# A change to a kernel

A Trainium2 kernel in raw Bass. Each change is traced through the code before it is run; then its result is given, and at the end why.

## The inputs

From the reference program:

~~~python
D_MODEL = 1024
BATCH = 1
SEQ = 1024
DEPTH = 1
GRID_W = 64
CTX_LEN = 256
HY_WIDTH = D_MODEL // 4
NA_HEAD_DIM = 64
NA_WIDTH = D_MODEL // 2
NA_HEADS = NA_WIDTH // NA_HEAD_DIM
LRU_WIDTH = D_MODEL // 4
LRU_BLOCKS = 4
MIX_WIDTH = HY_WIDTH + NA_WIDTH + LRU_WIDTH
IN_WIDTH = 3 * HY_WIDTH + 3 * NA_WIDTH + 2 * LRU_WIDTH
HY_ORDER = 2
HY_SHORT_CONV = 3
HY_BANDS = 16
HY_EMB = 2 * HY_BANDS + 1
HY_FILTER_HIDDEN = 64
HY_FAST_DECAY = 0.3
HY_SLOW_DECAY = 1.5
HY_DECAY_TARGET = 1e-2
NA_WIN_ROWS = 8
NA_WIN_COLS = 16
NA_COL_BLOCK = 16
NA_KEY_COLS = 32
LRU_CONV = 4
LRU_C = 8.0
D_FF = -(-8 * D_MODEL // (3 * 256)) * 256
RMS_EPS = 1e-6
NEG_INF = -1e30
kernel_name = 'hybrid_hyena_natten_rglru_diffusion_block'
~~~

The reference program's inputs, by name, type and shape:

~~~text
x: float32 [1, 1024, 1024]
c: float32 [1, 1024]
ctx: float32 [1, 256, 1024]
c_ctx: float32 [1024]
ada_w: float32 [1, 1024, 6144]
ada_b: float32 [1, 6144]
g_mix_pre: float32 [1, 1024]
g_mix_post: float32 [1, 1024]
g_ffn_pre: float32 [1, 1024]
g_ffn_post: float32 [1, 1024]
w_in: float32 [1, 1024, 2816]
w_out: float32 [1, 1024, 1024]
hy_conv_w: float32 [1, 3, 768]
hy_conv_b: float32 [1, 768]
hy_f_w1: float32 [1, 33, 64]
hy_f_b1: float32 [1, 64]
hy_f_w2: float32 [1, 64, 64]
hy_f_b2: float32 [1, 64]
hy_f_w3: float32 [1, 64, 1024]
hy_f_freq: float32 [1, 2, 64]
hy_bias: float32 [1, 2, 256]
na_rpb: float32 [1, 8, 15, 31]
lru_conv_w: float32 [1, 4, 256]
lru_conv_b: float32 [1, 256]
lru_wa: float32 [1, 2, 4, 64, 64]
lru_ba: float32 [1, 2, 256]
lru_wi: float32 [1, 2, 4, 64, 64]
lru_bi: float32 [1, 2, 256]
lru_lam: float32 [1, 2, 256]
ffn_w_gu: float32 [1, 1024, 5632]
ffn_w_down: float32 [1, 2816, 1024]
~~~

## The kernel

This version passes the check below. Parts that the changes do not touch are left out, as marked.

~~~python
import math
from contextlib import ExitStack
import numpy as np
import concourse.bass as bass
from concourse import mybir
F32 = mybir.dt.float32
F32R = mybir.dt.float32r
ALU = mybir.AluOpType
ACT = mybir.ActivationFunctionType
AX = mybir.AxisListType.X
ds = bass.ds
P = 128
D = 1024
SEQ = 1024
CTX = 256
KT = D // P
# ... lines 17 to 19 left out
HY = D // 4
# ... lines 21 to 31 left out
J_CTX, J_LAT, J_OUT, J_FFN = 0, 10, 54, 70
E_OUT, E_GU = 54, 70
RAD = 8
GRP = P // RAD
GU_JOBS, DOWN_JOBS = 2 * FT, 24
LRU_AFTER = (1, 3, 5, 7)
JOBS = J_FFN + 2 * (GU_JOBS + DOWN_JOBS)
def host_tables():
    t = np.arange(SEQ)
    i = np.arange(P)
    ang = np.pi * ((i[:, None] * (2 * i[None, :] + 1)) % 512) / 256
    c1 = np.stack([np.cos(ang), -np.sin(ang)], 1)
    mf = np.zeros((GRP, P, P))
    for g in range(P):
        q, G = g // GRP, g % GRP
        for j in range(RAD):
            f, sign = (g + 256 * j, 1.0) if j < 4 else (255 - g + 256 * (j - 4), -1.0)
            for b in range(RAD):
                psi = np.pi * ((b * (2 * f + 1)) % 4096) / 2048
                zre, zim, row = q * 16 + b, q * 16 + 8 + b, q * RAD + j
# ... lines 52 to 57 stand in the diff
    ang = np.float32(2 * math.pi) * tt[:, None] * bands[None, :]
    z = np.concatenate([tt[:, None], np.cos(ang), np.sin(ang)], 1).astype(np.float32).T
    deltas = np.abs(np.linspace(math.log(1e-2) / 0.3, math.log(1e-2) / 1.5, HY, dtype=np.float32))
    decay = np.exp(-tt[:, None] * deltas[None, :]).astype(np.float32)
    sel = np.zeros((32, GRID_W, GRID_W), np.float32)
    q = np.arange(GRID_W)
    start = np.clip(q - WIN_C // 2, 0, GRID_W - WIN_C)
    for kc in range(GRID_W):
        for qc in range(GRID_W):
            if start[qc] <= kc < start[qc] + WIN_C:
                sel[kc - qc + WIN_C - 1, kc, qc] = 1.0
            else:
                sel[31, kc, qc] = 1.0
    sel = np.concatenate([sel, sel], 2).reshape(32, GRID_W * P)
# ... lines 72 to 77 stand in the diff
        "ones": np.ones((P, P), np.float32),
    }
def units():
    out = []
    for r in range(0, ROWS, 2):
        k0 = min(max(r - WIN_R // 2, 0), ROWS - WIN_R)
        k1 = min(max(r + 1 - WIN_R // 2, 0), ROWS - WIN_R) + WIN_R
        if k1 - k0 > WIN_R:
            out.append((r, k0, k1 - k0, 14))
        else:
            out.append((r, k0, k1 - k0, k0 - r + 7 - 1))
    return out
UNITS = units()
def program(nc, A, out):
    ctx = ExitStack()
    with ctx:
        base = 16512
        def at(name, off, shape, dt=F32):
            return nc.alloc_sbuf_tensor_at(name, [P] + list(shape), dt, offset=base + off)
        def sem(name):
            return ctx.enter_context(nc.semaphore(name))
        P_HY, P_Q, P_KV, P_XG, H_, S_, SM = 24576, 49152, 65536, 116736, 124928, 157696, 206848
        arena = nc.alloc_sbuf_tensor("arena", [P, 212832 // 4], F32)
        raw = at("raw", 0, [2, D])
        w_hi = at("w_hi", 8192, [2, D], F32R)
        w_lo = at("w_lo", 16384, [2, D], F32R)
# ... lines 104 to 112 left out
        kacc = at("kacc", 106496, [D])
# ... lines 114 to 116 left out
        kabs = at("kabs", 16384, [2, D])
# ... lines 118 to 124 left out
        w3s = at("w3s", H_ + 20480, [D])
# ... lines 126 to 130 left out
        mprod = at("mprod", S_ + 4096, [D])
        macc = at("macc", S_ + 8192, [2, 2, P])
        ada0 = at("ada0", S_ + 12288, [4, D])
        dec = at("dec", S_ + 40960, [KT, HY])
        xin = at("xin", S_ + 32768, [2, D])
        xmod = at("xmod", S_ + 40960, [2, D])
        hb2_hi = at("hb2_hi", S_, [KT, HALF], F32R)
        hb2_lo = at("hb2_lo", S_ + 16384, [KT, HALF], F32R)
        xstat = at("xstat", S_ + 28672, [2, D])
        xsqr = at("xsqr", S_ + 36864, [D])
# ... lines 141 to 144 left out
        conv = at("conv", H_ + 24576, [2, SEQ])
        mf_t, ms_t, mi_t = at("mf_t", 0, [GRP, P]), at("ms_t", 8192, [GRP, P]), at("mi_t", 16384, [GRP, P])
        kspec = at("kspec", S_, [GRP, 2, HY])
        zt = at("zt", S_ + 32768, [GRP, HY])
        wt = at("wt", P_HY, [2 * RAD, HY])
        yb = at("yb", P_HY + 16384, [2, HY])
        wst = at("wst", P_HY + 18432, [3, HY])
        hyb = at("hyb", P_HY + 21504, [2, HY])
        hy0 = P_KV + 8 * 5120
        zs = at("zs", hy0, [4, 2, HY])
        prod = at("prod", hy0, [2, 2, HY])
        c1_t, c1i_t = at("c1_t", hy0 + 8192, [2, P]), at("c1i_t", hy0 + 9216, [2, P])
        zh = at("zh", H_ + 24576, [4, 2, HY])
        mix_hy = at("mix_hy", P_HY, [2, SEQ])
        bias = at("bias", H_, [HEADS, 23, GRID_W])
        A0 = H_ + 47104
        selt = at("selt", A0, [GRID_W, P])
        pr = at("pr", A0, [2, 832])
        pT = at("pT", A0 + 6656, [2, 7, P])
        qh, ql = at("qh", A0 + 13824, [SEQ], F32R), at("ql", A0 + 17920, [SEQ], F32R)
# ... lines 165 to 172 stand in the diff
        ada1 = at("ada1", P_HY + 14336, [2, D])
        x1 = at("x1", S_, [KT, SEQ])
        yo = [at("yo0", P_KV, [KT, HALF]), at("yo1", P_KV + 16384, [KT, HALF])]
        xr2 = at("xr2", P_HY + 8192, [4, D])
        yd = at("yd", S_ + 32768, [KT, HALF])
        hb3_hi = at("hb3_hi", S_ + 32768, [KT, HALF], F32R)
        hb3_lo = at("hb3_lo", P_KV + 32768, [KT, HALF], F32R)
        ysq = at("ysq", S_ + 2048, [HALF])
        yacc = at("yacc", S_ + 6144, [HALF])
        x1sq = at("x1sq", H_ + 16384, [KT, HALF])
        ost = at("ost", S_ + 32768, [4, D])
        a_hi = at("a_hi", P_HY, [FT, HALF], F32R)
        a_lo = at("a_lo", P_HY + 45056, [FT, HALF], F32R)
        F0 = P_HY + 90112
        g_t = at("g_t", F0, [HALF])
        sq = at("sq", F0, [2, HALF])
        a_f = at("a_f", F0 + 4096, [HALF])
        rstd = at("rstd", F0 + 6144, [HALF])
        nrm = at("nrm", F0 + 8192, [HALF])
        so = [SM]
        def small(name, shape):
            n = 4 * int(np.prod(shape))
            n = -(-n // 32) * 32
            t = at(name, so[0], shape)
            so[0] += n
            assert so[0] <= 212832 - 0, so[0]
            return t
        ident = small("ident", [P])
        ones = small("ones", [P])
        colA = small("colA", [96])
        colB = small("colB", [48])
# ... lines 204 to 209 stand in the diff
        gmix = small("gmix", [KT])
        gffn = small("gffn", [KT])
        ssq = small("ssq", [10])
        rx = small("rx", [10])
        lam = small("lam", [8, 4])
        hbias = small("hbias", [8])
        amax = small("amax", [2, 4])
        asum = small("asum", [2, 4])
        ps = ctx.enter_context(nc.psum_tensor("ps", [P, 8, 512], F32))
        raw_ld = [sem("raw_ld0"), sem("raw_ld1")]
        hi_done, lo_done, job_done, acc_free = sem("hi_done"), sem("lo_done"), sem("job_done"), sem("acc_free")
        ada_ld = [sem("ada_ld0"), sem("ada_ld1")]
        mix_ld = [sem(f"mix_ld{q}") for q in range(4)]
        mod_done, mod_rd = sem("mod_done"), sem("mod_rd")
        macc_ok, kspec_ld, nrm_ok, kh_ok = [sem(n) for n in ("macc_ok", "kspec_ld", "nrm_ok", "kh_ok")]
        ks_out = [sem("ks_out0"), sem("ks_out1")]
        spec = nc.dram_tensor("spec", (2, P, GRP, HY), F32, kind="Internal").ap()
        k_tab, k_s1, k_zs, kv_ps, kv_ok, k_acc = [sem(n) for n in ("k_tab", "k_s1", "k_zs", "kv_ps", "kv_ok", "k_acc")]
        k_out = [sem(f"k_out{r}") for r in range(4)]
        h_tab, f1_ps, f1_ev, f2_ps, p_ok, yb_ok, i1_ps, i1_ev, i2_ps, zh_ok, t2_ok = [
# ... lines 230 to 232 left out
        par_ld, flt_ld, dec_ld = sem("par_ld"), sem("flt_ld"), sem("dec_ld")
# ... lines 234 to 238 left out
        silt_ok, sil_ok, silp_ok = sem("silt_ok"), sem("sil_ok"), sem("silp_ok")
        f_ps, f_arg, f_sin = sem("f_ps"), sem("f_arg"), sem("f_sin")
        k_ps, k_dec, k_abs, k_eo, k_sum = [sem("k_" + n) for n in ("ps", "dec", "abs", "eo", "sum")]
# ... lines 242 to 249 left out
        st_free, st_ok, v_tp, v_ev, qk_done, mx_ok, exp_ok, t_done, pt_d, pt_a, pv_done, rec_ok, o_ok, ot_done, ot_free, modp, att_x = [
            sem(n) for n in ("st_free", "st_ok", "v_tp", "v_ev", "qk_done", "mx_ok", "exp_ok", "t_done", "pt_d",
                             "pt_a", "pv_done", "rec_ok", "o_ok", "ot_done", "ot_free", "modp", "att_x")]
# ... lines 253 to 261 left out
        w_in = A["w_in"][0].rearrange("(k p) n -> p k n", p=P)
        w_out = A["w_out"][0].rearrange("(k p) n -> p k n", p=P)
        w_gu = A["ffn_w_gu"][0].rearrange("(k p) n -> p k n", p=P)
        w_dn = A["ffn_w_down"][0].rearrange("(k p) n -> p k n", p=P)
        ada = A["ada_w"][0].rearrange("(k p) n -> p k n", p=P)
        x_tok = A["x"][0]
        c_tok = A["ctx"][0]
        BLOCKS = [(c_tok, 0, 2, 1, J_CTX, 10), (x_tok, 0, 4, 0, J_LAT, 22), (x_tok, 4, 4, 0, J_LAT + 22, 22)]
        TILES = [(src, t0 + t) for src, t0, cnt, _, _, _ in BLOCKS for t in range(cnt)]
        HB = [(hb_hi, hb_lo), (hb2_hi, hb2_lo), (hb_hi, hb_lo)]
        HS = [slice(0, HALF), slice(HALF, SEQ)]
        def mix_src(k, h):
            src = (mix_hy[:, k] if k < 2 else p_q[:, k - 2] if k < 6 else p_xg[:, k - 6])
            return src[:, HS[h]]
        def bias_ps(g, half):
            v = ps[64 * half:64 * half + 64, g % 4, 0:480].rearrange("p (j h r) -> p h r j", j=4, h=HEADS)
            return v[:, :, 1:15, :] if half == 0 else v[:, :, 0:14, :]
        def s_all(s):
            return ps[:, 2 * (s % 2):2 * (s % 2) + 2, :].rearrange("p a b -> p (a b)")
        @block.sync
# ... lines 282 to 287 stand in the diff
                src = r8(src)
                sp.dma_start(rowsA[off:off + src.shape[0], :], src).then_inc(par_ld, 16)
                off += src.shape[0]
            off = 0
            for name in ("hy_conv_w", "hy_conv_b", "lru_conv_w", "lru_conv_b", "lru_ba", "lru_bi", "lru_lam"):
                src = A[name][0] if len(A[name].shape) == 3 else A[name]
                for r in range(src.shape[0]):
                    v = r8(src[r])
                    sp.dma_start(rowsB[off:off + v.shape[0], :], v).then_inc(par_ld, 16)
                    off += v.shape[0]
            sp.dma_start(rowsC[0:1, 0:64], A["hy_f_b1"]).then_inc(par_ld, 16)
            sp.dma_start(rowsC[1:2, 0:64], A["hy_f_b2"]).then_inc(par_ld, 16)
            sp.dma_start(rowsC[2:4, 0:64], A["hy_f_freq"][0]).then_inc(par_ld, 16)
            sp.dma_start(zf[0:33, :], A["zfeat"]).then_inc(flt_ld, 16)
            sp.dma_start(w12[0:33, 0, :], A["hy_f_w1"][0]).then_inc(flt_ld, 16)
            sp.dma_start(w12[0:64, 1, :], A["hy_f_w2"][0]).then_inc(flt_ld, 16)
            sp.dma_start(w3s[0:64, :], A["hy_f_w3"][0]).then_inc(flt_ld, 16)
            sp.dma_start(dec[:], A["decay"]).then_inc(dec_ld, 16)
            sp.dma_start(c1_k[:].rearrange("p a n -> p (a n)"), A["c1"]).then_inc(k_tab, 16)
            sp.dma_start(mf_k[:].rearrange("p a n -> p (a n)"), A["mf"]).then_inc(k_tab, 16)
# ... lines 308 to 322 left out
            def ada_dma(dst, q, n, src, landed):
                if n is not None:
                    sp.wait_ge(mod_rd, n)
                sp.dma_start(dst[:, q, :].rearrange("p (k n) -> p k n", n=P), src).then_inc(landed[q], 16)
            def lru_w_dma():
                sp.wait_ge(l_zero, 1)
                for g, name in enumerate(("lru_wa", "lru_wi")):
                    for d in range(2):
                        for c in range(2):
                            for e in range(2):
                                sp.dma_start(l_w[64 * e:64 * e + 64, g * 4 + d * 2 + c, 64 * e:64 * e + 64],
                                             A[name][0, d, 2 * c + e]).then_inc(lw_ld, 16)
# ... lines 335 to 351 left out
            sp.dma_start(mf_t[:].rearrange("p a n -> p (a n)"), A["mf"]).then_inc(h_tab, 16)
            sp.dma_start(ms_t[:].rearrange("p a n -> p (a n)"), A["ms"]).then_inc(h_tab, 16)
            sp.dma_start(mi_t[:].rearrange("p a n -> p (a n)"), A["mi"]).then_inc(h_tab, 16)
            sp.wait_ge(l_done, 4)
            sp.dma_start(c1_t[:].rearrange("p a n -> p (a n)"), A["c1"]).then_inc(h_tab, 16)
            sp.dma_start(c1i_t[:].rearrange("p a n -> p (a n)"), A["c1i"]).then_inc(h_tab, 16)
# ... lines 358 to 364 left out
            for o in range(2):
# ... lines 366 to 371 left out
                if o == 0:
                    sp.wait_ge(c_ok, 6)
                    sp.dma_start(hyb[:].rearrange("p a b -> p (a b)"),
                                 A["hy_bias"].rearrange("a o c -> a (o c)").broadcast_to([P, 2 * HY])).then_inc(hyb_ld, 16)
# ... lines 376 to 385 left out
            sp.dma_start(rpbr[0:120, 0:31], A["na_rpb"][0].rearrange("h r c -> (h r) c")).then_inc(rp_ld, 16)
            sp.wait_ge(i1_ps, 32)
            sp.dma_start(selt[0:32, :, :], A["sel"].rearrange("j (k q) -> j k q", q=P)).then_inc(sel_ld, 16)
            sp.wait_ge(z_tp, 2)
            for b in range(2):
                ada_dma(ada1, b, 15 + b, ada[:, :, (16 + b) * P:(17 + b) * P], ada_ld)
            with sp.Fori(1, 16) as i:
                for b in range(2):
                    ada_dma(ada1, b, i * 2 + (15 + b), ada[:, :, ds((i * 2 + (16 + b)) * P, P)], ada_ld)
            sp.wait_ge(pv_done, 64)
            sp.wait_ge(mod_done, 50)
# ... lines 397 to 436 left out
        def _(act):
            def split(J, half, b):
# ... lines 439 to 441 left out
                act.activation(w_hi[:, b, :], raw[:, b, :], ACT.Copy).then_inc(hi_done, 1)
# ... lines 443 to 465 left out
            act.activation(sil_t[:], colA[:, 80:96], ACT.Tanh, scale=0.5).then_inc(silt_ok, 1)
# ... lines 467 to 471 left out
            def column_pass(n):
# ... lines 473 to 475 left out
                act.activation(zs_k[:, n % 4].rearrange("p a c -> p (a c)"), ps[:, n % 4, :], ACT.Copy).then_inc(k_zs, 1)
# ... lines 477 to 500 left out
            def tile_head(n, blk, t):
# ... lines 502 to 504 left out
                act.activation(HB[blk][0][:, :, t * P:(t + 1) * P],
                               xmod[:, n % 2, :].rearrange("p (k n) -> p k n", n=P), ACT.Copy).then_inc(x_hi, 1)
# ... lines 507 to 562 left out
            def channels_in(c):
                act.wait_ge(c_tp, c + 1)
                act.activation(tm[:, :, c // 2, (c % 2) * P:(c % 2) * P + P],
                               ps[:, 4 + 2 * (c % 2):6 + 2 * (c % 2), :].rearrange("p a (t n) -> p (a t) n", n=P),
                               ACT.Copy).then_inc(c_ev, 1)
            channels_in(0)
            channels_in(1)
            for o in range(2):
                for n in range(8):
# ... lines 572 to 575 left out
                    act.activation(zs[:, n % 4].rearrange("p a c -> p (a c)"), ps[:, n % 4, :], ACT.Copy).then_inc(f1_ev, 1)
# ... lines 577 to 579 left out
                for G in range(GRP):
# ... lines 581 to 584 left out
                    act.activation(wst[:, N % 3, :], ps[:, 2 + G % 2, 0:HY], ACT.Copy).then_inc(i1_ev, 1)
            for g in range(1, 16, 2):
                act.wait_ge(b_ps, g + 1)
                act.activation(bias[0:64, :, 0:14, 4 * g:4 * g + 4], bias_ps(g, 0), ACT.Copy)
                act.activation(bias[64:128, :, 0:14, 4 * g:4 * g + 4], bias_ps(g, 1), ACT.Copy).then_inc(b_eva, 1)
            act.wait_ge(b_evd, 8)
            act.wait_ge(b_eva, 8)
            act.activation(bias[64:128, :, 15:23, :], bias[64:128, :, 3:11, :], ACT.Copy).then_inc(b_eva, 1)
            with act.Fori(0, 4) as hp:
                act.wait_ge(st_free, hp + 1)
                act.wait_ge(cols_ok, 1)
                act.activation(vst[:], p_kv[:, ds(hp + 4, 1), :].rearrange("p a n -> p (a n)"), ACT.Copy).then_inc(vst_ok, 1)
                act.activation(kh[:], p_kv[:, ds(hp, 1), :].rearrange("p a n -> p (a n)"), ACT.Copy)
                act.activation(qh[:], p_q[:, ds(hp, 1), :].rearrange("p a n -> p (a n)"), ACT.Copy).then_inc(kh_ok, 1)
                act.wait_ge(v_tp, hp + 1)
                act.activation(vtm[:, 4:8, :], ps[:, 5, :].rearrange("p (a b) -> p a b", b=P), ACT.Copy)
                act.activation(vtm[:, 8:10, :], ps[:, 6, 0:256].rearrange("p (a b) -> p a b", b=P), ACT.Copy).then_inc(v_ev, 1)
                for s in range(17):
                    if s < 16:
                        L = UNITS[s // 2][2] * GRID_W
                        act.wait_ge(mx_ok, hp * 16 + (s + 1))
                        act.activation(pr[:, s % 2, 0:L], pr[:, s % 2, 0:L], ACT.Exp,
                                       bias=amax[:, s % 2, 2:3], accum_out=asum[:, s % 2, 0:1])
                        act.activation(pr[:, s % 2, L:L + CTX], s_all(s)[:, L:L + CTX], ACT.Exp,
                                       bias=amax[:, s % 2, 2:3], accum_out=asum[:, s % 2, 1:2]).then_inc(exp_ok, 1)
                    if s >= 1:
                        u = s - 1
# ... lines 612 to 617 stand in the diff
                            ins = act.activation(pT[0:64, u % 2, 6, :], ps[0:64, 6, 256:384], ACT.Copy)
                        ins.then_inc(pt_a, 1)
            act.wait_ge(ot_free, 34)
            def mix_heads(h, hi):
                for k in range(KT):
                    act.activation(hi[:, k, :], mix_src(k, h), ACT.Copy).then_inc(m_hi, 1)
            def evac_out(j):
                act.wait_ge(job_done, J_OUT + j + 1)
                act.activation(yo[j // 8][:, j % 8, :], ps[:, j % 2, :], ACT.Copy).then_inc(acc_free, 1)
            def root(N):
                act.wait_ge(n_var, N + 1)
                act.activation(nrm[:], nrm[:], ACT.Sqrt).then_inc(n_sqrt, 1)
            def h2_heads(h, ks):
                for k in ks:
                    act.wait_ge(n_h, KT * h + k + 1)
                    act.activation(hb_hi[:, k, :], sq[:, k % 2, :], ACT.Copy).then_inc(n_hh, 1)
            def x1_squares(ks):
                for k in ks:
                    act.wait_ge(n_x1, k + 1)
                    act.activation(x1sq[:, k, :], x1[:, k, HS[0]], ACT.Square).then_inc(n_sq, 1)
# ... lines 638 to 655 left out
            for h in range(2):
                J0 = J_FFN + h * (GU_JOBS + DOWN_JOBS)
                def gu_tile(i, mid=None):
# ... lines 659 to 666 left out
                    act.activation(a_hi[:, ds(i, 1), :].rearrange("p a c -> p (a c)"), a_f[:], ACT.Copy).then_inc(g_ah, 1)
# ... lines 668 to 687 left out
            for q in range(2, 4):
                act.wait_ge(o_tp, 4 + q + 1)
                act.activation(ost[:, q, :], ps[:, 2 * q:2 * q + 2, :].rearrange("p a b -> p (a b)"), ACT.Copy).then_inc(o_ea, 1)
# ... lines 691 to 766 left out
        def _(dve):
            class Chain:
# ... lines 769 to 774 left out
                def loop(self, i, per):
                    self.i, self.per, self.start = i, per, self.n
                def end(self, times):
                    assert self.n - self.start == self.per, (self.n - self.start, self.per)
                    self.n, self.i = self.start + self.per * times, None
            link = Chain()
            def evac(i, J, dst, scale=1.0):
                dve.wait_ge(job_done, J + 1)
                dve.tensor_scalar(dst, i, scale, None, ALU.mult).then_inc(acc_free, 1)
            for _ in range(2):
                dve.nop().then_inc(acc_free, 1)
                dve.nop().then_inc(dn_free, 1)
                dve.nop().then_inc(mod_done, 1)
                dve.nop().then_inc(ks_out[_], 16)
                dve.nop().then_inc(ot_free, 1)
            dve.nop().then_inc(modp, 1)
            dve.nop().then_inc(st_free, 1)
            dve.wait_ge(cols_ps, 1)
            dve.tensor_copy(colA[:], ps[:, 2, 0:96])
            dve.tensor_copy(colB[:, 0:46], ps[:, 2, 96:142])
            dve.tensor_copy(colC[0:64, :], ps[0:64, 2, 142:146]).then_inc(cols_ok, 1)
# ... lines 796 to 802 stand in the diff
                if layer == 1:
                    dve.wait_ge(f_sin, 1)
                link(dve.tensor_scalar(farg[0:64, :], z, colC[0:64, layer:layer + 1], colC[0:64, 2 + layer:3 + layer],
                                       ALU.add, ALU.mult))
                link(dve.tensor_scalar(fturn[0:64, :], farg[0:64, :], 1.0 / (2 * math.pi), MAGIC, ALU.mult, ALU.add))
                link(dve.tensor_scalar(fturn[0:64, :], fturn[0:64, :], MAGIC, None, ALU.subtract))
                for part in (TWO_PI_HEAD, TWO_PI_REST):
                    link(dve.scalar_tensor_tensor(farg[0:64, :], fturn[0:64, :], -part, farg[0:64, :], ALU.mult, ALU.add))
                dve.tensor_scalar(farg[0:64, :], farg[0:64, :], 3.1415925, -3.1415925, ALU.min, ALU.max).then_inc(f_arg, 1)
            dve.wait_ge(dec_ld, 16)
            for t in range(KT):
                s = t % 2
                dve.wait_ge(k_ps, t + 1)
                if t >= 2:
                    dve.wait_ge(k_abs, t - 1)
                for o in range(2):
                    link(dve.tensor_tensor(kt_[:, s, o], ps[:, 4 + 2 * s + o, :].rearrange("p (a b) -> p a b", a=2),
                                           dec[:, t:t + 1, :].broadcast_to([P, 2, HY]), ALU.mult))
                if t == 0:
                    link(dve.memset(kt_[0:1, s, :, 1, :], 0.0))
                dve.nop().then_inc(k_dec, 1)
# ... lines 824 to 834 left out
            def mod_products(tile, prod, cond):
                return dve.tensor_tensor(prod[:].rearrange("p (k n) -> p k n", n=P), tile.rearrange("p (k n) -> p k n", n=P),
                                         sil[:, cond, :].unsqueeze(2).broadcast_to([P, KT, P]), ALU.mult)
            def mod_reduce(prod, acc):
                return dve.tensor_reduce(acc, prod[:].rearrange("p (k n) -> p n k", n=P), axis=AX, op=ALU.add)
            dve.wait_ge(x_sq, 10)
            dve.tensor_scalar(rx[:], ssq[:], 1.0 / D, EPS, ALU.mult, ALU.add).then_inc(x_rs, 1)
            with dve.Fori(0, 4) as i:
                link.loop(i, 16)
                for q in range(4):
# ... lines 845 to 849 left out
                    dve.wait_ge(mod_done, i * 4 + (q + 1))
                    for cond in range(2):
                        link(mod_products(ada0[:, q, :], mprod, cond))
                        link(mod_reduce(mprod, macc[:, b, cond, :]))
                    dve.nop().then_inc(mod_rd, 1)
            link.end(4)
            dve.wait_ge(mod_done, 18)
# ... lines 857 to 905 left out
            dve.nop().then_inc(lam_d, 1)
# ... lines 907 to 940 left out
            for c in range(2):
# ... lines 942 to 952 left out
                dve.nop().then_inc(l_conv, 1)
# ... lines 954 to 957 left out
                for d in range(2):
# ... lines 959 to 980 left out
                    dve.nop().then_inc(l_done, 1)
            evac_to(22)
            def short_conv(c):
# ... lines 984 to 990 left out
                dve.nop().then_inc(c_ok, 1)
# ... lines 992 to 1026 left out
                add_direct(0)
                for bp in range(4):
                    if bp < 3:
                        add_direct(bp + 1)
                    dve.wait_ge(t2_ok, 4 * o + bp + 1)
                    dve.tensor_tensor(pair(bp, 0), zh[:, bp], pair(bp, 1 + o), ALU.mult).then_inc(z_ok, 1)
            link(dve.memset(rpbt[0:32, :], NEG))
            dve.wait_ge(rp_tp, 1)
            dve.tensor_copy(rpbt[0:31, :], ps[0:31, 2, 0:120]).then_inc(rp_ok, 1)
            for c in range(2):
                dve.wait_ge(z_tp, c + 1)
                dve.tensor_copy(mix_hy[:, c, :].rearrange("p (a b) -> p b a", b=RAD),
                                ps[:, 4 + 2 * c:6 + 2 * c, :].rearrange("p x (b a) -> p (x b) a", a=P)).then_inc(z_ev, 1)
            for g in range(0, 16, 2):
                dve.wait_ge(b_ps, g + 1)
                dve.tensor_copy(bias[0:64, :, 0:14, 4 * g:4 * g + 4], bias_ps(g, 0))
                dve.tensor_copy(bias[64:128, :, 0:14, 4 * g:4 * g + 4], bias_ps(g, 1)).then_inc(b_evd, 1)
            dve.wait_ge(b_evd, 8)
            dve.wait_ge(b_eva, 8)
            link(dve.tensor_copy(bias[0:64, :, 14:22, :], bias[0:64, :, 2:10, :]))
# ... lines 1047 to 1053 stand in the diff
                                            1.0, None, ALU.mult)
                link(ins)
                dve.wait_ge(kh_ok, hp + 1)
                dve.tensor_tensor(kl[:], p_kv[:, ds(hp, 1), :].rearrange("p a n -> p (a n)"), kh[:].bitcast(F32), ALU.subtract)
                link(dve.tensor_tensor(ql[:], p_q[:, ds(hp, 1), :].rearrange("p a n -> p (a n)"), qh[:].bitcast(F32), ALU.subtract))
                dve.nop().then_inc(st_ok, 1)
                dve.wait_ge(v_tp, hp + 1)
                dve.tensor_copy(vtm[:, 0:4, :], ps[:, 4, :].rearrange("p (a b) -> p a b", b=P)).then_inc(v_ev, 1)
                for s in range(19):
                    if 1 <= s <= 16:
                        u, e = s - 1, (s - 1) % 2
                        n = UNITS[u // 2][2] * GRID_W + CTX
                        dve.wait_ge(exp_ok, hp * 16 + (u + 1))
                        link(dve.tensor_tensor(asum[:, e, 2:3], asum[:, e, 0:1], asum[:, e, 1:2], ALU.add))
                        link(dve.reciprocal(asum[:, e, 3:4], asum[:, e, 2:3]))
                        dve.tensor_scalar(pr[:, e, 0:n], pr[:, e, 0:n], asum[:, e, 3:4], None, ALU.mult).then_inc(nrm_ok, 1)
                    if s >= 4 and s % 2 == 0:
                        qt = (s - 4) // 2
                        dve.wait_ge(pv_done, hp * 16 + (2 * qt + 2))
                        dve.tensor_scalar(p_q[:, ds(hp, 1), qt * P:(qt + 1) * P].rearrange("p a n -> p (a n)"),
                                          ps[:, 7, (qt % 2) * P:(qt % 2 + 1) * P], 1.0, None, ALU.mult).then_inc(ot_free, 1)
                    if s < 16:
                        _, _, kr, slot0 = UNITS[s // 2]
                        L, e = kr * GRID_W, s % 2
                        if s >= 2:
                            dve.wait_ge(t_done, hp * 16 + (s - 1))
                        dve.wait_ge(qk_done, hp * 16 + (s + 1))
                        dve.tensor_reduce(amax[:, e, 1:2], s_all(s)[:, L:L + CTX], axis=AX, op=ALU.max)
                        link(dve.tensor_tensor_reduce(out=pr[:, e, 0:L], in0=s_all(s)[:, 0:L],
                                                      in1=bst[e][:, slot0:slot0 + kr, :].rearrange("p a b -> p (a b)"),
                                                      scale=1.0, scalar=-3.0e38, op0=ALU.add, op1=ALU.max,
                                                      accum_out=amax[:, e, 0:1]))
                        dve.tensor_scalar(amax[:, e, 2:3], amax[:, e, 0:1], amax[:, e, 1:2], -1.0,
# ... lines 1087 to 1103 stand in the diff
            dve.wait_ge(modp, 5)
            link(dve.tensor_tensor(gmix[:], mod[:, 16:24, 0], colA[:, 8:16], ALU.mult))
            link(dve.tensor_tensor(gffn[:], mod[:, 40:48, 0], colA[:, 24:32], ALU.mult))
            link(dve.scalar_tensor_tensor(affn[:], mod[:, 32:40, 0], 1.0, colA[:, 16:24], ALU.add, ALU.mult))
            for k in range(5):
                dve.wait_ge(m_hi, k + 1)
                dve.tensor_tensor(hb_lo[:, k, :], mix_src(k, 0), hb_hi[:, k, :].bitcast(F32), ALU.subtract).then_inc(m_ld, 1)
            def add_square(v, k, acc, tmp):
                link(dve.tensor_tensor(acc[:] if k == 0 else tmp[:], v, v, ALU.mult))
                if k:
                    link(dve.tensor_tensor(acc[:], acc[:], tmp[:], ALU.add))
            def rstd_of(N):
                dve.wait_ge(n_ps, N + 1)
                dve.tensor_scalar(nrm[:], ps[:, 6, :], 1.0 / D, EPS, ALU.mult, ALU.add).then_inc(n_var, 1)
                dve.wait_ge(n_sqrt, N + 1)
                link(dve.reciprocal(rstd[:], nrm[:]))
            def add_mixed(h, ks):
                for k in ks:
                    T = KT * h + k
                    link(dve.scalar_tensor_tensor(a_f[:], yo[h][:, k, :], gmix[:, k:k + 1], rstd[:], ALU.mult, ALU.mult))
# ... lines 1124 to 1135 left out
            def add_ffn(h, ks):
                for k in ks:
                    link(dve.scalar_tensor_tensor(a_f[:], yd[:, k, :], gffn[:, k:k + 1], rstd[:], ALU.mult, ALU.mult))
                    link(dve.tensor_tensor(x1[:, k, HS[h]], a_f[:], x1[:, k, HS[h]], ALU.add))
                    if h == 1:
                        dve.nop().then_inc(n_fin, 1)
# ... lines 1142 to 1144 left out
            dve.nop().then_inc(n_sum, 1)
# ... lines 1146 to 1151 left out
            dve.nop().then_inc(n_sum, 1)
            rstd_of(1)
            ffn_input(0, range(KT))
            for h in range(2):
                J0, E0 = J_FFN + h * (GU_JOBS + DOWN_JOBS), E_GU + h * GU_JOBS
                def gu_tile(i):
# ... lines 1158 to 1163 left out
                    dve.nop().then_inc(g_a, 1)
# ... lines 1165 to 1167 left out
                    dve.nop().then_inc(g_al, 1)
                if h == 0:
# ... lines 1170 to 1173 left out
                    dve.nop().then_inc(n_sum, 1)
# ... lines 1175 to 1182 left out
                    dve.nop().then_inc(n_sum, 1)
                else:
# ... lines 1185 to 1189 left out
                    dve.nop().then_inc(n_fin, 1)
# ... lines 1191 to 1198 left out
                with dve.Fori(4, FT) as i:
                    link.loop(i - 4, 1)
# ... lines 1201 to 1215 left out
                dve.nop().then_inc(n_sum, 1)
            rstd_of(5)
            add_ffn(1, range(KT))
            for q in range(2):
                dve.wait_ge(o_tp, 4 + q + 1)
                dve.tensor_copy(ost[:, q, :], ps[:, 2 * q:2 * q + 2, :].rearrange("p a b -> p (a b)")).then_inc(o_ev, 1)
        @block.tensor
        def _(pe):
            def product(J, b, dst, rhs, nk=KT, start=True, stop=True, between=None, ready=None):
                pe.wait_ge(hi_done, J + 1)
                for k in range(nk):
                    if ready:
                        ready(k)
                    for n, x in enumerate(rhs(k)):
                        pe.matmul(dst, w_hi[:, b, k * P:(k + 1) * P], x, start=start and k == 0 and n == 0, stop=False)
                if between:
                    between()
                pe.wait_ge(lo_done, J + 1)
                for k in range(nk):
# ... lines 1235 to 1241 stand in the diff
            pe.transpose(ps[:, 2, 96:142], rowsB[0:46, :], ident[0:46, 0:46])
            pe.transpose(ps[0:64, 2, 142:146], rowsC[0:4, 0:64], ident[0:4, 0:4]).then_inc(cols_ps, 1)
            pe.wait_ge(flt_ld, 64)
            for j in range(2):
                ins = pe.matmul(ps[0:64, 4 + j, :], w12[0:33, 0, :], zf[0:33, j * 512:(j + 1) * 512], start=True, stop=True)
            ins.then_inc(f_ps, 1)
            pe.wait_ge(f_sin, 1)
            for j in range(2):
                ins = pe.matmul(ps[0:64, 6 + j, :], w12[0:64, 1, :], h1[0:64, j * 512:(j + 1) * 512], start=True, stop=True)
            ins.then_inc(f_ps, 1)
            pe.wait_ge(f_sin, 2)
            def taps(t):
                if t >= 2:
                    pe.wait_ge(k_dec, t - 1)
                for o in range(2):
                    ins = pe.matmul(ps[:, 4 + 2 * (t % 2) + o, :], h2f[0:64, t::KT],
                                    w3s[0:64, o * 512:(o + 1) * 512], start=True, stop=True)
                ins.then_inc(k_ps, 1)
            def columns(t):
# ... lines 1261 to 1276 left out
            for o in range(2):
                ins = pe.matmul(ps[:, 4 + o, :], ones[:], kacc[:, o * 512:(o + 1) * 512], start=True, stop=True)
# ... lines 1279 to 1289 left out
            def mod_sums(i):
                for b in range(2):
                    pe.wait_ge(mod_rd, i * 2 + (b + 1))
                    for cond in range(2):
                        ins = pe.matmul(ps[:, 7, i * 4 + 2 * b + cond:i * 4 + 2 * b + cond + 1], macc[:, b, cond, :], ones[:, 0:1], start=True, stop=True)
                    ins.then_inc(mod_done, 1)
# ... lines 1296 to 1416 left out
            with pe.Fori(0, 4) as hp:
                pe.wait_ge(vst_ok, hp + 1)
# ... lines 1419 to 1421 left out
                pe.wait_ge(st_ok, hp + 1)
                def scores(s):
                    e, (_, k0, kr, _) = s % 2, UNITS[s // 2]
                    if s >= 2:
                        pe.wait_ge(exp_ok, hp * 16 + (s - 1))
                    hh, qs = slice(64 * e, 64 * e + 64), slice((s // 2) * P, (s // 2 + 1) * P)
                    L, key0 = kr * GRID_W, CTX + k0 * GRID_W
                    parts = [(ps[:, 2 * e, :], key0, 512), (ps[:, 2 * e + 1, L - 512:L - 512 + CTX], 0, CTX)]
                    if L > 512:
                        parts.insert(1, (ps[:, 2 * e + 1, 0:L - 512], key0 + 512, L - 512))
                    for dst, a, w in parts:
                        for n, (q_, k_) in enumerate(((qh, kh), (qh, kl), (ql, kh))):
                            ins = pe.matmul(dst, q_[hh, qs], k_[hh, a:a + w], start=n == 0, stop=n == 2)
                    ins.then_inc(qk_done, 1)
                def turn(u):
                    e, kr = u % 2, UNITS[u // 2][2]
                    L = kr * GRID_W
                    if u == 0:
                        pe.wait_ge(v_ev, hp * 2 + 2)
                    pe.wait_ge(nrm_ok, hp * 16 + (u + 1))
                    for c in range(4):
# ... lines 1443 to 1448 stand in the diff
                        ins = pe.transpose(ps[0:64, 6, 256:384], pr[:, e, 512:576], ident[:])
                    ins.then_inc(t_done, 1)
                def values(u):
                    e, (_, k0, kr, _) = u % 2, UNITS[u // 2]
                    pe.wait_ge(pt_a, hp * 16 + (u + 1))
                    hh, qt = slice(64 * e, 64 * e + 64), u // 2
                    o_ = ps[64 * e:64 * e + 64, 7, (qt % 2) * P:(qt % 2 + 1) * P]
                    for c in range(4):
                        pe.matmul(o_, vtm[:, 2 + k0 // 2 + c, hh], pT[:, e, c, :], start=c == 0, stop=False)
                    if kr > WIN_R:
                        pe.matmul(o_, vtm[0:64, 2 + k0 // 2 + 4, hh], pT[0:64, e, 6, :], start=False, stop=False)
                    for c in range(2):
                        ins = pe.matmul(o_, vtm[:, c, hh], pT[:, e, 4 + c, :], start=False, stop=c == 1)
                    ins.then_inc(pv_done, 1)
                for s in range(18):
                    if s < 16:
                        scores(s)
                    if 1 <= s <= 16:
                        turn(s - 1)
                    if s >= 2 and s % 2 == 0:
# ... lines 1469 to 1481 stand in the diff
                pe.matmul(ps[:, 6, :], ones[:], acc[:], start=True, stop=True).then_inc(n_ps, 1)
            def x_turns(Ts):
                for T in Ts:
                    pe.wait_ge(xr_ld, 64 * (T // KT + 1))
                    if T >= 4:
                        pe.wait_ge(n_x1, T - 3)
                    k = T % KT
                    for q in range(4):
                        ins = pe.transpose(ps[:, 2 + T % 4, q * P:(q + 1) * P], xr2[:, q, k * P:(k + 1) * P], ident[:])
                    ins.then_inc(n_tp, 1)
            pe.wait_ge(ot_free, 34)
            pe.wait_ge(modp, 5)
            def project(i, ready=None):
                for b in range(2):
                    pe.wait_ge(acc_free, i * 2 + (E_OUT + b + 1))
                    product(i * 2 + (J_OUT + b), b, ps[:, b, :], hb_of, ready=ready if b == 0 else None)
            project(0, lambda k: pe.wait_ge(m_ld, k + 1) if k < 5 else pe.wait_ge(m_lo, k - 4))
            with pe.Fori(1, 4) as i:
                project(i)
            pe.wait_ge(m_lo, 11)
# ... lines 1502 to 1570 left out
def kernel(**inputs):
# ... lines 1572 to 1574 left out
    arrays = {name: np.ascontiguousarray(inputs[name]) for name in _INS}
    arrays.update(host_tables())
    aps = {}
    for name, a in arrays.items():
        aps[name] = nc.dram_tensor(f"in_{name}", a.shape, mybir.dt.from_np(a.dtype), kind="ExternalInput").ap()
    out = nc.dram_tensor("out_y", (1, SEQ, D), F32, kind="ExternalOutput").ap()
# ... lines 1581 to 1583 left out
~~~

## The check

Each version is built for the chip and then run in the instruction-level simulator with its race detector on. The run must end, and the outputs must be finite and agree with the reference within bounds. A version can fail by a data race, a semaphore race, a deadlock, NaN or inf, wrong values, a read of memory that it has not written, or a refusal by the build. The simulator fills memory that was never written with NaN and refuses most reads of bytes that still belong to an earlier tile. The race detector takes semaphore waits and drains, with what follows from them, as order. Queue order serves between TensorE's matmuls and transposes, except in the row-tile case below; on another engine it does not order a compute instruction's write after an earlier compute instruction's read, whatever the distance. It also counts as data races, when nothing orders them, two engines on one PSUM bank and 32-partition quadrant, reads included; two matmuls from different row tiles of one tiling mode into one bank and quadrant; and two Pool instructions in which different Q7 cores both read or both write the same 16 partitions, the cores being counted from each operand's start partition. A wait on an engine's compute instruction covers its earlier compute instructions. Most reads of SBUF or PSUM bytes last written under another tensor's name are refused, padding included.

## Change 1, to the kernel above

~~~diff
--- before.py
+++ after.py
@@ -52,6 +52,9 @@
                 mf[G, zre, row], mf[G, zim, row] = np.cos(psi), sign * np.sin(psi)
                 mf[G, zre, 64 + row], mf[G, zim, 64 + row] = -np.sin(psi), sign * np.cos(psi)
     ms = np.concatenate([-mf[:, :, 64:], mf[:, :, :64]], 2)
+    selc = np.zeros((P, 2))
+    for r in range(4):
+        selc[32 * r, 0], selc[32 * r + 1, 1] = 1.0, 1.0
     rows = lambda m: np.ascontiguousarray(m.transpose(1, 0, 2).reshape(P, GRP * P).astype(np.float32))
     tt = t.astype(np.float32) / np.float32(SEQ)
     bands = np.arange(1, 17, dtype=np.float32)
@@ -72,6 +75,7 @@
     return {
         "c1": np.ascontiguousarray(c1.reshape(P, 2 * P).astype(np.float32)),
         "c1i": np.ascontiguousarray(c1.transpose(2, 1, 0).reshape(P, 2 * P).astype(np.float32)),
+        "selc": np.ascontiguousarray(selc.astype(np.float32)),
         "mf": rows(mf), "ms": rows(ms), "mi": rows(mf.transpose(0, 2, 1)), "zfeat": np.ascontiguousarray(z),
         "decay": np.ascontiguousarray(decay.reshape(P, KT, HY)),
         "sel": np.ascontiguousarray(sel), "ident": np.eye(P, dtype=np.float32),
@@ -165,8 +169,7 @@
         kh, kl = at("kh", A0 + 22016, [ALL], F32R), at("kl", A0 + 27136, [ALL], F32R)
         bst = [at("bst0", 0, [23, GRID_W]), at("bst1", 5888, [23, GRID_W])]
         vst = at("vst", 11776, [ALL])
-        mprod1 = at("mprod1", 16896, [D])
-        macc1 = at("macc1", 20992, [2, P])
+        arow1 = at("arow1", 20992, [2, P])
         vtm = at("vtm", P_HY + 8192, [10, P])
         rpbt = at("rpbt", P_HY + 13312, [120])
         rpbr = at("rpbr", S_ + 8192, [32])
@@ -204,6 +207,8 @@
         colC = small("colC", [4])
         sil = small("sil", [2, KT])
         sil_t = small("sil_t", [16])
+        silp = small("silp", [KT, 32])
+        selc = small("selc", [2])
         mod = small("mod", [48, 2])
         amix = small("amix", [KT, 2])
         affn = small("affn", [KT])
@@ -282,6 +287,7 @@
         def _(sp):
             sp.dma_start(ident[:], A["ident"]).then_inc(par_ld, 16)
             sp.dma_start(ones[:], A["ones"]).then_inc(par_ld, 16)
+            sp.dma_start(selc[:], A["selc"]).then_inc(par_ld, 16)
             r8 = lambda ap: ap.rearrange("(k p) -> k p", p=P)
             off = 0
             for src in [A[n][0] for n in ("g_mix_pre", "g_mix_post", "g_ffn_pre", "g_ffn_post", "ada_b", "c")] + [A["c_ctx"]]:
@@ -612,6 +618,8 @@
                         if u >= 2:
                             act.wait_ge(pv_done, hp * 16 + (u - 1))
                         act.wait_ge(t_done, hp * 16 + (u + 1))
+                        if u % 2:
+                            act.activation(arow1[:, u // 2 % 2, :], ps[:, 6, 384:512], ACT.Copy)
                         act.activation(pT[:, u % 2, 0:4, :], ps[:, 4 + u % 2, :].rearrange("p (a b) -> p a b", b=P), ACT.Copy)
                         ins = act.activation(pT[:, u % 2, 4:6, :], ps[:, 6, 0:256].rearrange("p (a b) -> p a b", b=P), ACT.Copy)
                         if UNITS[u // 2][2] > WIN_R:
@@ -796,7 +804,9 @@
             dve.wait_ge(cols_ok, 1)
             dve.wait_ge(silt_ok, 1)
             link(dve.scalar_tensor_tensor(sil_t[:], sil_t[:], 1.0, colA[:, 80:96], ALU.add, ALU.mult))
-            dve.tensor_scalar(sil[:].rearrange("p a b -> p (a b)"), sil_t[:], 0.5, None, ALU.mult).then_inc(sil_ok, 1)
+            link(dve.tensor_scalar(sil[:].rearrange("p a b -> p (a b)"), sil_t[:], 0.5, None, ALU.mult))
+            link(dve.memset(silp[:], 0.0))
+            dve.tensor_copy(silp[:, :, 0:2], sil[:].rearrange("p a k -> p k a")).then_inc(sil_ok, 1)
             for layer in range(2):
                 dve.wait_ge(f_ps, layer + 1)
                 z = ps[0:64, 4 + 2 * layer:6 + 2 * layer, :].rearrange("p a b -> p (a b)")
@@ -1047,7 +1057,7 @@
             dve.wait_ge(b_eva, 9)
             dve.wait_ge(b_ok, 1)
             with dve.Fori(0, 4) as hp:
-                link.loop(hp, 58)
+                link.loop(hp, 50)
                 for e in range(2):
                     ins = dve.tensor_scalar(bst[e][:].rearrange("p a b -> p (a b)"),
                                             bias[:].rearrange("p h a b -> p h (a b)")[:, ds(hp * 2 + e, 1), :].rearrange("p o n -> p (o n)"),
@@ -1087,17 +1097,6 @@
                                           ALU.max, ALU.mult).then_inc(mx_ok, 1)
                         if s == 15:
                             dve.nop().then_inc(st_free, 1)
-                    if s % 2 == 1 and s < 16:
-                        j = s // 2
-                        dve.wait_ge(ada_ld[j % 2], hp * 64 + 16 * (j // 2 + 1))
-                        link(mod_products(ada1[:, j % 2, :], mprod1, 0))
-                    elif 2 <= s <= 16:
-                        j = s // 2 - 1
-                        if j >= 2:
-                            dve.wait_ge(mod_done, hp * 8 + (16 + 2 + j - 1))
-                        mod_reduce(mprod1, macc1[:, j % 2, :]).then_inc(mod_rd, 1)
-                        dve.wait_ge(mod_rd, hp * 8 + (16 + j + 1))
-                        dve.nop().then_inc(macc_ok, 1)
                 link.end(4)
                 dve.wait_ge(mod_done, hp * 8 + 26)
                 dve.tensor_tensor(mod[:, ds(hp * 8 + 16, 8), 0], ps[:, 7, 384:392], colA[:, ds(hp * 8 + 48, 8)], ALU.add).then_inc(modp, 1)
@@ -1235,7 +1234,7 @@
                     ins = pe.matmul(dst, w_lo[:, b, k * P:(k + 1) * P], rhs(k)[0], start=False, stop=stop and k == nk - 1)
                 ins.then_inc(job_done, 1)
                 return ins
-            npar = 2 + 7 + sum(A[n].shape[1] if len(A[n].shape) == 3 else 1 for n in
+            npar = 3 + 7 + sum(A[n].shape[1] if len(A[n].shape) == 3 else 1 for n in
                                ("hy_conv_w", "hy_conv_b", "lru_conv_w", "lru_conv_b", "lru_ba", "lru_bi", "lru_lam")) + 3
             pe.wait_ge(par_ld, 16 * npar)
             pe.transpose(ps[:, 2, 0:96], rowsA[0:96, :], ident[0:96, 0:96])
@@ -1443,6 +1442,13 @@
                         pe.transpose(ps[:, 4 + e, c * P:(c + 1) * P], pr[:, e, c * P:(c + 1) * P], ident[:])
                     if u >= 1:
                         pe.wait_ge(pt_a, hp * 16 + u)
+                    if u % 2:
+                        j = u // 2
+                        pe.wait_ge(ada_ld[j % 2], hp * 64 + 16 * (j // 2 + 1))
+                        for k in range(KT):
+                            ins = pe.matmul(ps[32 * (k % 4):32 * (k % 4) + 32, 6, 384:512], silp[:, k, :],
+                                            ada1[:, j % 2, k * P:(k + 1) * P], start=k < 4, stop=k >= 4)
+                        ins.then_inc(mod_rd, 1)
                     for c in range(2):
                         ins = pe.transpose(ps[:, 6, c * P:(c + 1) * P], pr[:, e, L + c * P:L + (c + 1) * P], ident[:])
                     if L > 512:
@@ -1469,13 +1475,12 @@
                         pe.wait_ge(ot_free, hp * 8 + (s // 2 + 1))
                     if s == 2:
                         pe.wait_ge(modp, hp + 1)
+                    if s >= 2:
+                        values(s - 2)
                     if s >= 3 and s % 2 == 1:
                         j = (s - 3) // 2
-                        pe.wait_ge(macc_ok, hp * 8 + (j + 1))
-                        pe.matmul(ps[:, 7, 384 + j:385 + j], macc1[:, j % 2, :], ones[:, 0:1],
+                        pe.matmul(ps[:, 7, 384 + j:385 + j], arow1[:, j % 2, :], selc[:, 0:1],
                                   start=True, stop=True).then_inc(mod_done, 1)
-                    if s >= 2:
-                        values(s - 2)
             hb_of = lambda k: (hb_hi[:, k, :], hb_lo[:, k, :])
             def sum_over_features(N, acc):
                 pe.wait_ge(n_sum, N + 1)
~~~

### Trace

1. Hunks in order.
 - Host table `selc` [128,2]: rows 32r hold (1,0), rows 32r+1 hold (0,1). It is also returned by name.
 - SBUF: `mprod1` and `macc1` go; `arow1` [2,128] sits at offset 20992.
 - Smalls: `silp` [8,32] and `selc` [2] are added.
 - SP: one more `par_ld` DMA.
 - ACT: for odd u, copies `ps[:, 6, 384:512]` to `arow1`.
 - DVE: builds `silp`; `link.loop` goes from 58 to 50; the attention-loop mod block goes, with its waits on `ada_ld`, `mod_done`, `mod_rd` and its `macc_ok` increment.
 - PE: `npar` 2 becomes 3; eight matmuls in `turn(u)` for odd u go to bank 6, columns 384:512, with `mod_rd`. In the s loop, `values(s - 2)` moves ahead of the bank 7 mod matmul, and the `macc_ok` wait goes.

2. Space. Smalls in bytes: 512+512+384+192+32+64+64 = 1760; silp 1024 and selc 32 give 2816; mod 384, amix 64, affn, gmix and gffn 32 each give 3360; ssq 64, rx 64, lam 128, hbias, amax and asum 32 each give 3712. 206848 + 3712 = 210560, below 212832. `arow1` covers 20992 to 22016; `vst` ends at 11776 + 5120 = 16896 and P_HY starts at 24576. It fits.

3. Chain count. The removed block had one `link` per odd s below 16, eight in all, and `mod_reduce` was not linked. 58 − 8 = 50, so the `end` assertion agrees.

4. `selc` and `silp` before first read. `selc` lands under `par_ld`, and PE waits `16 * npar` with npar raised by one. `silp` is memset whole, then columns 0:2 are copied from `sil`, with links between. Is PE ordered after that copy? `mod_sums` waits `mod_rd`, incremented by a `dve.nop()` behind later `link` calls, whose `dchain` waits on DVE compute instructions cover its earlier compute instructions, and the nop's increment passes that on. Closed by `pe.wait_ge(mod_rd, i * 2 + (b + 1))`.

5. The eight matmuls. Output partitions start at 0, 32, 64, 96, which the Trainium skill's TensorE page allows for column tiles. K is 128, so no row tile differs. k = 0..3 start one group per quadrant and k = 4..7 accumulate in the same quadrants. The PSUM page gives `first_mm` clearing per bank and written quadrant, so these groups do not disturb one another, and every row of columns 384:512 is written. Bank 6 transposes for u follow the groups' end.

6. Bank 6 between engines. Does ACT still read it? For odd u, `pe.wait_ge(pt_a, hp * 16 + u)` precedes the new matmuls; at u=1 that is ACT's completion of u=0. ACT's new copy follows `t_done >= hp*16+u+1`, on an instruction later than the matmuls. Its own `pt_a` comes after the copy. No overlap is left there.

7. `arow1`. Read at s odd, j=(s-3)//2, with `values(s-2)` first waiting `pt_a >= hp*16 + s-1`; the copy for u = s-2 = 2j+1 lies before that increment. s=3: u=1, j=0. s=17: u=15, j=7. Overwriting: the copy for j follows `t_done` of turn(2j+1) at s=2j+2, after the read for j-2 at s=2j-1 on the same PE queue. Earlier users of those bytes, such as `mi_t`, are PE operands, also covered by `t_done`. RAW and WAR both hold.

8. `mod_rd`, `ada_ld`. The first phase gives 16. DMA m waits 15+m, meaning job m-2 is finished; PE at job m waits DMA m. m=2: needs 17, supplied by j=0. m=31: needs 46, supplied by job 29. No cycle. PE adds only after its own earlier waits up to 16, so the change of incrementing engine is ordered. The values match: `sum_k silp*ada1`, then selection of rows 0, 32, 64, 96, gives the old sum for condition 0.

9. Bank 7. PE writes it in `values` (columns 0:256) and in the mod matmul (`ps[:, 7, 384 + j]`, all 128 partitions). DVE reads it with `dve.wait_ge(pv_done, hp * 16 + (2 * qt + 2))` followed by `tensor_scalar(... ps[:, 7, ...])`, then `ot_free`. Is the mod matmul on one definite side of that read?
 - Before the change, at s=3 the order was mod matmul j=0, then values(1), which raises `pv_done` to 2. The DVE wait on 2 then covered the mod matmul.
 - Now at s=3, values(1) raises `pv_done` to 2 and the mod matmul j=0 is issued behind it. DVE at its s=4 waits `pv_done >= 2` and reads bank 7, columns 0:128, all quadrants.
 - PE's next wait on that read is `ot_free >= hp*8 + 3` at s=4, after the mod matmul. It holds back values(2), not the mod matmul.

10. Could another wait put the mod matmul first? DVE's s=4 evacuation is preceded by `exp_ok >= 4`, which comes from scores(3), issued at the start of PE's s=3, ahead of values(1) and the mod matmul. The `t_done` and `qk_done` waits of DVE's s=4 come after the evacuation. `mod_done` is waited on only after the s loop, at `hp * 8 + 26`. The removed block held no cover that survives. Nothing orders the pair.

11. Other trips. s=9: values(7) raises `pv_done` to 8, then mod j=3; DVE s=10 reads qt=3 on 8. s=17: values(15) gives 16, then mod j=7; DVE s=18 reads qt=7 on 16, before its `mod_done` wait. The same pair is open on each of the eight odd steps, in every hp.

12. Severity. The addresses differ (columns 384+j against 0:256), but the PSUM page states that a TensorE write and a VectorE read on one bank and quadrant collide even at disjoint columns, and the detector counts that pair. Values are arithmetically right and nothing deadlocks. The forecast is a data race on PSUM bank 7, first between the j=0 mod matmul and the qt=0 evacuation of hp=0.

Verdict before the run: it fails with a data race (chance of passing: 4 in 100).

### Result

The version failed with a data race.

~~~text
PsumBankConflict: PSUM bank conflict (core 0): DVE READ(ps) and the earlier PE WRITE(ps) both use PSUM bank 7, partitions 0-31, and nothing orders them: the earlier instruction is PE instruction #1851 and engine DVE is only synchronized with PE instructions through #1850.
Prior Instruction I-6374 :  PE Matmult out=[dt.float32@ps_set+3968:[[4096, 128], [1, 1]]] in=[dt.float32@selc_157_set:[[2, 128], [1, 1]], dt.float32@arow1_126_set:[[256, 128], [1, 128]]] start_tensor_calc=True stop_tensor_calc=True tile_size=(128, 128) tile_position=(0, 0)  update:S[mod_done]++1
Current Instruction I-3593 : DVE TensorScalarPtr wait:S[pv_done]>=R[DVE_tmp_3533] out=[dt.float32@p_q_53_set:R[DVE_tmp_3504][[4096, 128], [1, 128]]] in=[dt.float32@ps_set+3584:[[4096, 128], [1, 128]], 1] op0=AluOpType.mult reverse0=False op1=AluOpType.bypass reverse1=False apply_transpose=False is_tensor_scalar_addr=False is_scalar_tensor_tensor=False is_tensor_tensor_scan=False negate_second_output=False  update:S[ot_free]++1
~~~

## Trying a fix

Step 9 found this fault: PE #1851 is the mod matmul (`ps+3968` is bank 7, column 384), and `pv_done` orders DVE's `ps+3584` read only through #1850, `values(1)`. The matmul must precede `values(s - 2)`, with its own `pt_a` wait for `arow1`.

~~~diff
--- before.py
+++ after.py
@@ -1476,10 +1476,11 @@
                     if s == 2:
                         pe.wait_ge(modp, hp + 1)
+                    if s >= 3 and s % 2 == 1:
+                        j = (s - 3) // 2
+                        pe.wait_ge(pt_a, hp * 16 + (s - 1))
+                        pe.matmul(ps[:, 7, 384 + j:385 + j], arow1[:, j % 2, :], selc[:, 0:1],
+                                  start=True, stop=True).then_inc(mod_done, 1)
                     if s >= 2:
                         values(s - 2)
-                    if s >= 3 and s % 2 == 1:
-                        j = (s - 3) // 2
-                        pe.matmul(ps[:, 7, 384 + j:385 + j], arow1[:, j % 2, :], selc[:, 0:1],
-                                  start=True, stop=True).then_inc(mod_done, 1)
             hb_of = lambda k: (hb_hi[:, k, :], hb_lo[:, k, :])
             def sum_over_features(N, acc):
~~~

Each mod matmul now follows the even step's `ot_free` wait, which covers the previous evacuation, and precedes the `values` call whose `pv_done` releases the next one. The added wait equals the one inside `values`, so it adds no cycle, and it covers ACT's `arow1` copy. No count or space changes. What remains is a fault later in the run that the first one hid, in bank 6, the `w_lo` reuse or left-out lines; none is visible. Chance of passing: 88 in 100.

The patched version passed the check.

The run confirms that the order now holds in the simulator; the patched version was not run on a chip. The patch cures the race, keeps the whole row-sum scheme, and leaves the wait inside `values` redundant on odd steps. "The matmul must precede `values(s - 2)`" is too strong: by the printed counts, a DVE wait for `hp * 8 + 19 + qt` on `mod_done` before each evacuation would order the pair too.

## Why change 1 failed

The deciding rule is the PSUM page's, and the check states it too: a TensorE write and a VectorE read of one bank and quadrant must be ordered. Before the change the mod matmul stood ahead of `values(s - 2)`, so the `pv_done` wait covered it. That page reports status 1004 and wrong data when they overlap, so a chip run (not run here) is exposed whenever the two coincide.

The trace in hindsight. The forecast of the trace was right. Steps 9 and 10 decided it, and both hold. The message confirms the pair by its operands: `ps_set+3968` is column 384, so j=0, and the read at `ps_set+3584` fits an even qt. It does not print the loop trip, so hp=0 is likely only.

Step 8 rested partly on left-out lines, since the calls of `mod_sums` are not printed. So did step 7, where it calls the earlier users of the `arow1` bytes PE operands: `kabs` and `w_lo` cover those bytes too, and the lines that write `w_lo` or use `kabs` are left out. The patched version's pass supports the rest of the new path in the simulator.

To carry over. When a matmul is moved behind the instruction whose semaphore releases another engine's read of the same PSUM bank and quadrant, check which wait still covers it, even if the columns are disjoint.
